# Transformer decoder layer: differential attention, memory attention, and mixture-of-experts feed-forward

A Trainium2 kernel in raw Bass, and a series of changes to it. Each change is traced through the code, then its result is given.

Each engine runs its own stream in one block, and semaphores order the streams; `filled` and `drained` count the jobs of each PSUM bank. After the attention parts, PE's `serve` handles one expert per call: it multiplies 64 gathered token slots in `x_e` by the up pieces into `banks[0:2]`, ACT and DVE form the gated hidden values, and PE applies the down pieces and, in the next call or after the last one, scatters the result into `acc`, which is banks 4 to 7. SP loads six pieces per expert into twelve slots and reuses a slot after `pieces_used`, `up_done` or `down_done` has counted its last read. DVE's `choose` writes the selection `pick` for the next expert, and PE's `gather` uses it to bring that expert's tokens into `banks[3]`. For the first expert the tokens are gathered in two halves into `banks[3]` and `banks[7]`, `take_tokens` copies them to `x_e`, and `start_sum` then opens the sums in banks 4 to 7 with the scaled residual.

## The inputs

The reference program's inputs, by name, type and shape:

~~~text
x: float32 [1, 256, 1024]
mem: float32 [1, 256, 1024]
w_in: float32 [1, 1024, 3072]
diff_lambda_q1: float32 [1, 64]
diff_lambda_k1: float32 [1, 64]
diff_lambda_q2: float32 [1, 64]
diff_lambda_k2: float32 [1, 64]
diff_subln_g: float32 [1, 128]
w_mix_out: float32 [1, 1024, 1024]
ln1_g: float32 [1, 1024]
ln1_b: float32 [1, 1024]
mem_ln_g: float32 [1024]
mem_ln_b: float32 [1024]
w_mem_q: float32 [1, 1024, 1024]
w_mem_kv: float32 [1, 1024, 2048]
w_mem_o: float32 [1, 1024, 1024]
ln2_g: float32 [1, 1024]
ln2_b: float32 [1, 1024]
w_router: float32 [1, 1024, 32]
b_router: float32 [1, 32]
w_mlp1: float32 [1, 32, 1024, 2048]
b_mlp1: float32 [1, 32, 2048]
w_mlp2: float32 [1, 32, 1024, 1024]
b_mlp2: float32 [1, 32, 1024]
ln3_g: float32 [1, 1024]
ln3_b: float32 [1, 1024]
~~~

## The kernel

This version passes the check below. Parts that the changes do not touch are left out, as marked.

~~~python
from contextlib import ExitStack
import math
import numpy as np
import concourse.bass as bass
from concourse import mybir
F32 = mybir.dt.float32
F32R = mybir.dt.float32r
BF16 = mybir.dt.bfloat16
I32 = mybir.dt.int32
ALU = mybir.AluOpType
ACT = mybir.ActivationFunctionType
AX = mybir.AxisListType
ds = bass.ds
P = 128
D = 1024
S = 256
NT = S // P
KC = D // P
HD = 64
MAPS = 16
GROUP = 4
SEG = 3 * P
SCALE = HD ** -0.5
MEM_HEADS = 4
MEM_SCALE = (D // MEM_HEADS) ** -0.5
ROT = 8
E = 32
TOPK = 4
SLOTS = 64
FF = 1024
LIMIT = 7.0
SW_ALPHA = 1.702
EPS = 1e-5
ALPHA = 2.0 ** 0.25
LAMBDA_INIT = 0.2
BIG = 1e30
PIECES = 6
UP_PIECES = 4
NSLOT = 2 * PIECES
PLACE = [0, 2, 4, 6, 8, 12, 10, 14, 18, 16, 20, 22]
EARLY = {12: [0], 33: [1], 38: [2], 42: [3], 57: [4]}
UNITS = 4
RAW = 8
SPLIT = 6
BY_TILE = [(t, q) for t in range(NT) for q in range(2)]
BY_HALF = [(t, q) for q in range(2) for t in range(NT)]
C_ID, C_IOTA, C_HOT, C_MASK, C_COS, C_SIN, C_TRI = 0, 128, 192, 225, 609, 625, 641
C_KEPT, C_TRIG_END, C_END = 225, 641, 769
BLOCKS = [("in", b) for b in range(6)] + [("kv", 2), ("kv", 3), ("out", 0), ("out", 1), ("kv", 0), ("kv", 1),
                                          ("q", 0), ("q", 1), ("o", 0), ("o", 1)]
def shape_constants():
    c = np.zeros((P, C_END), np.float32)
    row, col = np.arange(P)[:, None], np.arange(P)[None, :]
    c[:, C_ID:C_ID + P] = row == col
    causal = np.where(col <= row, 0.0, -BIG)
# ... lines 56 to 60 left out
    inv = (np.float32(500000.0) ** (-np.arange(0, 2 * ROT, 2, dtype=np.float32) / np.float32(2 * ROT))).astype(np.float32)
    ang = np.arange(S, dtype=np.float32)[:, None] * inv[None, :]
    for t in range(NT):
        c[:, C_COS + ROT * t:C_COS + ROT * (t + 1)] = np.cos(ang[P * t:P * (t + 1)])
# ... lines 65 to 105 left out
def decoder_layer(nc, a):
# ... lines 107 to 109 left out
    with ExitStack() as ctx:
        def sb(name, shape, dt=F32):
            return ctx.enter_context(nc.sbuf_tensor(name, shape, dt))
        def sem(name):
            return ctx.enter_context(nc.semaphore(name))
        banks = [ctx.enter_context(nc.psum_tensor(f"bank{i}", [P, 512], F32)) for i in range(8)]
# ... lines 116 to 153 left out
        def at_place(name, shape, dt, place, skip=0):
            return nc.alloc_sbuf_tensor_at(name, shape, dt, offset=ring_at + 8192 * place + skip)
# ... lines 156 to 173 left out
        def in_place(name, shape, dt, place):
            size = math.prod(shape[1:]) * (2 if dt == BF16 else 4)
            at = filled_to.get(place, 0)
            filled_to[place] = at + size
            assert at + size <= 8192
            return at_place(name, shape, dt, place, at)
# ... lines 180 to 231 left out
        hot_ready, hot_used = sem("hot_ready"), sem("hot_used")
        pick_ready, pick_w_ready = sem("pick_ready"), sem("pick_w_ready")
        gathered, x_e_ready = sem("gathered"), sem("x_e_ready")
        up_done, up_read = sem("up_done"), sem("up_read")
        glu_ready, sig_ready, act_ready, hid_ready = sem("glu_ready"), sem("sig_ready"), sem("act_ready"), sem("hid_ready")
# ... lines 237 to 240 left out
        out_written = sem("out_written")
        def bank_for(pe, *name):
            b, n = plan[name]
            if n:
                pe.wait_ge(drained[b], n)
            return banks[b]
        def filled_by(*name):
            return filled[plan[name][0]]
        def drained_by(*name):
            return drained[plan[name][0]]
        def wait_filled(eng, *name):
            b, n = plan[name]
            eng.wait_ge(filled[b], n + 1)
            return banks[b]
        def wait_drained(eng, *name):
            b, n = plan[name]
            eng.wait_ge(drained[b], n + 1)
# ... lines 258 to 260 left out
        def wait_unit_used(eng, u):
            blk, q = u // UNITS, u % UNITS
            if q < UNITS - 1:
                eng.wait_ge(unit_used, (UNITS - 1) * blk + q + 1)
            else:
                wait_filled(eng, *last_job[blk])
        def expert_src(e, k):
            if k < UP_PIECES:
                r = 2 * P * k
                return a["w_mlp1"][0, ds(e, 1), r:r + 2 * P, :].rearrange("a (p c) n -> p (a c n)", c=2)
            r = 4 * P * (k - UP_PIECES)
            return a["w_mlp2"][0, ds(e, 1), r:r + 4 * P, :].rearrange("a (p c) n -> p (a c n)", c=4)
        def slot(k):
            return ring[:, PLACE[k]:PLACE[k] + 2, :].rearrange("p a n -> p (a n)")
        def take_part(eng, part, t):
            src = rest[:, t, :] if part else h[:, t, :]
            eng.tensor_tensor(rest[:, t, :], src, h_parts[:, t, part, :], ALU.subtract).then_inc(rest_ready[t], 1)
        block = ctx.enter_context(nc.Block())
        @block.sync
        def _(sp):
            def load_unit(u):
                tensor, cb = BLOCKS[u // UNITS]
                q = u % UNITS
                src = w_dram[tensor][256 * q:256 * (q + 1), 512 * cb:512 * (cb + 1)]
                sp.dma_start(w_raw[:, u % RAW, :, :], src.rearrange("(c p) n -> p c n", c=2)).then_inc(unit_in[u % RAW], 16)
            def row(ap):
                return ap.broadcast_to([P, ap.shape[1]])
            def load_gains(gain, bias):
                sp.dma_start(gb[:, 0, :], row(gain)).then_inc(gb_in, 16)
                sp.dma_start(gb[:, 1, :], row(bias)).then_inc(gb_in, 16)
# ... lines 291 to 350 left out
            def load(e, k, at):
                sp.dma_start(slot(at), expert_src(e, k)).then_inc(piece_in[at], 16)
            def wait_piece_used(before, k):
                if k == UP_PIECES - 1:
                    sp.wait_ge(up_done, before + 1)
                elif k == PIECES - 1:
                    sp.wait_ge(down_done, before + 1)
                else:
                    sp.wait_ge(pieces_used, before * (PIECES - 2) + (k + 1 if k < UP_PIECES else k))
            def prefetch(slots):
                for at in slots:
                    free_slot(at)
                    load(at // PIECES, at % PIECES, at)
            for u in range(RAW, UNITS * len(BLOCKS)):
                wait_unit_used(sp, u - RAW)
                load_unit(u)
                if u == 33:
                    sp.wait_ge(ln_ready, 4)
                    load_gains(a["ln1_g"], a["ln1_b"])
                if u == 42:
                    wait_filled(sp, "oT", 1, 1)
                    for i in range(3):
                        sp.dma_start(bias_f[E * i:E * (i + 1), :], a["b_mlp1"][0]).then_inc(bias_in, 16)
                if u == 56:
                    sp.wait_ge(ln_ready, 8)
                    load_gains(a["ln2_g"], a["ln2_b"])
                prefetch(EARLY[u] if u in EARLY else [])
            prefetch(range(5, NSLOT - 1))
            def load_expert(e, before, parity, pieces=range(PIECES)):
                for k in pieces:
                    wait_piece_used(before, k)
                    load(e, k, PIECES * parity + k)
            load_expert(2, 0, 0, range(3))
            prefetch([NSLOT - 1])
            load_expert(2, 0, 0, range(3, PIECES))
            load_expert(3, 1, 1)
            with sp.Fori(1, E // 2 - 1) as i:
                for parity in range(2):
                    load_expert(sp.snap(2 * i + parity + 2), sp.snap(2 * i + parity), parity)
            sp.wait_ge(sweeps_ready, 1)
            sweeps = sp.value_load(sweeps_i[0:1, 0:1], min_val=1, max_val=S // SLOTS)
            with sp.If(sweeps > 1):
                with sp.Fori(0, sp.snap(sweeps - 1)) as s:
                    with sp.Fori(0, E // 2) as i:
                        for parity in range(2):
                            load_expert(sp.snap(2 * i + parity), sp.snap(s * E + 2 * i + (E - 2 + parity)), parity)
            sp.wait_ge(up_done, sp.snap(sweeps * E))
            for i, name in enumerate(("ln3_g", "ln3_b")):
                sp.dma_start(last_gb[:, i, :], row(a[name])).then_inc(last_gb_in, 16)
            for t in range(NT):
                for q in range(2):
                    sp.wait_ge(ln_ready, 12 + 2 * t + q + 1)
                    sp.dma_start(a["out"][0, P * t:P * (t + 1), 512 * q:512 * (q + 1)],
                                 result[:, t, 512 * q:512 * (q + 1)]).then_inc(out_written, 16)
            sp.wait_ge(out_written, 16 * 2 * NT)
        @block.gpsimd
        def _(pool):
            steps = [0]
            def step(ins):
                steps[0] += 1
                ins.then_inc(pool_step, 1)
                pool.wait_ge(pool_step, steps[0])
            step(pool.memset(half[:, :], -0.5))
            def inverse_root(n):
                pool.wait_ge(var_ready, n + 1)
                pool.tensor_tensor(ln_s[:, n, 1:2], ln_s[:, n, 0:1], half[:, 0:1], ALU.pow).then_inc(rstd_ready, 1)
# ... lines 417 to 423 left out
        def _(pe):
            def turn_rows(name, src, t, q):
                b = bank_for(pe, name, t, q)
                for j in range(4):
                    c = 4 * q + j
                    last = pe.transpose(b[:, P * j:P * (j + 1)], src[:, t, P * c:P * (c + 1)], ident)
                last.then_inc(filled_by(name, t, q), 1)
            def turned_rows(name):
                def before(c):
                    if c % 4 == 0:
                        for t in range(NT):
                            wait_drained(pe, name, t, c // 4)
                return before
            def three_passes(out, stationary, moving, start, stop):
                pe.matmul(out, stationary[0], moving[0], start=start, stop=False)
                pe.matmul(out, stationary[1], moving[0], start=False, stop=False)
                return pe.matmul(out, stationary[0], moving[1], start=False, stop=stop)
            def weights(u, c, cols):
                return [w_high[:, (u + 2) % SPLIT, c % 2, cols], w_low[:, u % RAW, c % 2, cols]]
            def project_rows(blk, act_, names, before=None, by_tile=False, between=None):
                b = [bank_for(pe, *names[t]) for t in range(NT)]
                for tiles in ([[0], [1]] if by_tile else [[0, 1]]):
                    for c in range(KC):
                        u = UNITS * blk + c // 2
                        if tiles[0] == 0:
                            if c % 2 == 0:
                                pe.wait_ge(low_ready, u + 1)
                            if before:
                                before(c)
                        if tiles[0] and between:
                            between(c)
                        for t in tiles:
                            mm = three_passes(b[t][:, :], [act_[:, part, c, P * t:P * (t + 1)] for part in range(2)],
                                              weights(u, c, slice(0, 512)), c == 0, c == KC - 1)
                            if c == KC - 1:
                                mm.then_inc(filled_by(*names[t]), 1)
                        if c % 2 and c < KC - 1 and tiles[-1] == NT - 1:
                            mm.then_inc(unit_used, 1)
            def project_cols(blk, act_, name, cb, before=None):
                b = [bank_for(pe, name, cb, j) for j in range(4)]
                for c in range(KC):
                    u = UNITS * blk + c // 2
                    if c % 2 == 0:
                        pe.wait_ge(low_ready, u + 1)
                    if before:
                        before(c)
                    for j in range(4):
                        mm = three_passes(b[j][:, 0:S], weights(u, c, slice(P * j, P * (j + 1))),
                                          [act_[:, part, c, :] for part in range(2)], c == 0, c == KC - 1)
                        if c == KC - 1:
                            mm.then_inc(filled_by(name, cb, j), 1)
                    if c % 2 and c < KC - 1:
                        mm.then_inc(unit_used, 1)
            def turn_heads(kind, index):
                pe.wait_ge(roped, index + 1)
                for t in range(NT):
                    b = bank_for(pe, "T" + kind, t)
                    for j in range(4):
                        last = pe.transpose(b[:, P * j:P * (j + 1)], qk_raw[:, t, index % 2, P * j:P * (j + 1)], ident)
                    last.then_inc(filled_by("T" + kind, t), 1)
            def score_pair(m):
                b = [bank_for(pe, "S", m + i) for i in range(2)]
                rows = [slice(HD * i, HD * (i + 1)) for i in range(2)]
                j = m % 8 // 2
                for i in range(2):
                    pe.matmul(b[i][:, P:SEG], qT[rows[i], j, P:S], kT[rows[i], j, :], start=True, stop=True)
                for i in range(2):
                    pe.matmul(b[i][:, 0:P], qT[rows[i], j, 0:P], kT[rows[i], j, 0:P], start=True, stop=True)\
                        .then_inc(filled_by("S", m + i), 1)
            def probs_at(j):
                return (j // 2, 2 * (j % 2)) if j < 4 else (2 + (j - 4) // 4, (j - 4) % 4)
            def turn_probs(j):
                g, i = probs_at(j)
                if j < 4:
                    pe.wait_ge(mixed, g + 1)
                else:
                    pe.wait_ge(exp_ready, g + 1)
                b = bank_for(pe, "TA", j)
                for n in range(3):
                    last = pe.transpose(b[:, P * n:P * (n + 1)], scores[:, g % 2, i, P * n:P * (n + 1)], ident)
                last.then_inc(filled_by("TA", j), 1)
            def weigh(j):
                wait_drained(pe, "TA", j)
                b = bank_for(pe, "PV", j)
                w = P if j < 4 else HD
                col = P * j if j < 4 else 512 + HD * (j - 4)
                at = aT[:, j % GROUP, :]
                pe.matmul(b[:, 0:w], at[:, 0:P], v[:, 0, col:col + w], start=True, stop=True)
                pe.matmul(b[:, P:P + w], at[:, P:2 * P], v[:, 0, col:col + w], start=True, stop=False)
                pe.matmul(b[:, P:P + w], at[:, 2 * P:3 * P], v[:, 1, col:col + w], start=False, stop=True)\
                    .then_inc(filled_by("PV", j), 1)
            def turn_x(q):
                for t in range(NT):
                    pe.wait_ge(x_in[2 * q + t], 16)
                    turn_rows("xT", h, t, q)
            def other_half_of_x(c):
                if c == 2:
                    turn_x(1)
                turned_rows("xT")(c)
            turn_x(0)
            for i, kind in enumerate(("dq", "dk", "dv")):
                project_rows(i, left, ((kind, 0), (kind, 1)), other_half_of_x if i == 0 else None)
            b = bank_for(pe, "cs")
            pe.wait_ge(sums_ready, 1)
            pe.matmul(b[:, 0:2 * E], router_b[:, 0:P // E, :].rearrange("p c n -> p (c n)"),
                      router_sums[:, :, :].rearrange("p a n -> p (a n)"), start=True, stop=True)\
                .then_inc(filled_by("cs"), 1)
            turn_heads("dq", 0)
# ... lines 532 to 573 left out
            project_rows(8, left, (("mix", 0, 0), ("mix", 0, 1)), turned_rows("oT"))
            project_rows(9, left, (("mix", 1, 0), ("mix", 1, 1)), by_tile=True)
            project_cols(10, left_m, "kmT", 0)
            for t in range(NT):
# ... lines 578 to 581 left out
            def turn_mem_probs(hd):
                pe.wait_ge(pm_ready, hd + 1)
                b = bank_for(pe, "TP", hd)
                for mt in range(2):
                    for t in range(NT):
# ... lines 587 to 589 left out
            def weigh_mem(hd):
                wait_drained(pe, "TP", hd)
                b = bank_for(pe, "PM", hd)
                for i in range(2):
                    c = 2 * hd + i
# ... lines 595 to 598 left out
            for cb in range(2):
                project_cols(12 + cb, left, "qmT", cb, turned_rows("h1T") if cb == 0 else None)
                if cb == 1:
                    turn_mem_probs(0)
# ... lines 603 to 606 left out
                for hd in (2 * cb, 2 * cb + 1):
                    b = bank_for(pe, "MS", hd)
                    for t in range(NT):
                        for i in range(2):
# ... lines 611 to 622 left out
            def mem_outputs(c):
                if c % 2 == 0:
                    wait_drained(pe, "PM", c // 2)
            project_rows(14, left_o, (("mo", 0, 0), ("mo", 0, 1)), mem_outputs)
            def turn_sums(t, q):
                wait_drained(pe, "mo", q, t)
                turn_rows("rT", h, t, q)
            def between(c):
                if c == 2:
                    turn_sums(0, 0)
                    turn_sums(1, 0)
                elif c == 5:
                    turn_sums(0, 1)
            def logits(t, chunks):
                b = bank_for(pe, "lg", t)
                for c in chunks:
                    if c % 4 == 0:
# ... lines 640 to 644 left out
            def start_sum(t):
                for g in range(2):
                    b = bank_for(pe, "Y", t, g)
                    mm = pe.matmul(b[:, :], diag[:, :], h[:, t, 512 * g:512 * (g + 1)], start=True, stop=False)
                return mm
            def gather_first(t, q):
                for c in range(4 * q, 4 * q + 4):
                    at = 2 * P * (c // 2) + c % 2
                    mm = pe.matmul(banks[3 + 4 * q][:, SLOTS * c:SLOTS * (c + 1)], h[:, t, at:at + 2 * P - 1:2],
                                   pick_first[:, t, :], start=(t == 0 and c % 4 == 0), stop=(t == 1 and c % 4 == 3))
                return mm
            project_rows(15, left_o, (("mo", 1, 0), ("mo", 1, 1)), by_tile=True, between=between)
            logits(0, range(0, 2))
            turn_sums(1, 1)
            logits(0, range(2, KC))
            logits(1, range(KC))
            b = bank_for(pe, "rank", 0)
            pe.wait_ge(mask_ready, 1)
            pe.matmul(b[:, 0:E], tri_b[:, :], mask_b[:, 0, :], start=True, stop=True).then_inc(filled_by("rank", 0), 1)
            pe.wait_ge(drained[3], bank_jobs[3])
            pe.wait_ge(first_ready, 1)
            pe.wait_ge(ln_ready, 10)
            gather_first(0, 0)
            b = bank_for(pe, "rank", 1)
            pe.wait_ge(mask_ready, 3)
            pe.matmul(b[:, 0:E], ones_b[:, :], mask_b[:, 0, :], start=True, stop=False)
            pe.matmul(b[:, 0:E], tri_b[:, :], mask_b[:, 1, :], start=False, stop=True)
            pe.matmul(b[:, E:2 * E], ones_b[:, :], mask_b[:, 0, :], start=True, stop=False)
            pe.matmul(b[:, E:2 * E], ones_b[:, :], mask_b[:, 1, :], start=False, stop=True)\
                .then_inc(filled_by("rank", 1), 1)
            bank_for(pe, "Y", 1, 1)
            gather_first(0, 1)
            pe.wait_ge(first_ready, 2)
            pe.wait_ge(ln_ready, 11)
            gather_first(1, 0).then_inc(first_half, 1)
            pe.wait_ge(ln_ready, 12)
            gather_first(1, 1).then_inc(gathered, 1)
            up, ty, xg = banks[0:2], banks[2], banks[3]
            acc = [[banks[4 + 2 * t + g] for g in range(2)] for t in range(NT)]
            for i in range(3):
                pe.wait_ge(drained[i], bank_jobs[i])
            def gather():
                for c in range(KC):
                    for n in range(6):
                        t, part = n // 3, n % 3
                        at = 2 * P * (c // 2) + c % 2
                        mm = pe.matmul(xg[:, SLOTS * c:SLOTS * (c + 1)], h_parts[:, t, part, at:at + 2 * P - 1:2],
                                       pick[:, t, :], start=(n == 0), stop=(n == 5))
                mm.then_inc(gathered, 1)
            def scatter(last):
                for t in range(NT):
                    for g in range(2):
                        rows = slice(64 * g, 64 * g + SLOTS)
                        mm = pe.matmul(acc[t][g][:, :], back[rows, t, :], y_e[rows, :], start=False, stop=last)
                        if last:
                            mm.then_inc(all_added, 1)
                if not last:
                    mm.then_inc(scattered, 1)
            def add_down_bias():
                pe.wait_ge(wt_ready, 1)
                for t in range(NT):
                    mm = pe.transpose(ty[0:E, P * t:P * (t + 1)], wt[:, t, 0:E], ident)
                mm.then_inc(wt_turned, 1)
                pe.wait_ge(wtT_ready, 1)
                pe.wait_ge(b2_in, 16)
                for t in range(NT):
                    for g in range(2):
                        mm = pe.matmul(acc[t][g][:, :], wtT[:, P * t:P * (t + 1)], b2[:, 512 * g:512 * (g + 1)],
                                       start=False, stop=False)
                mm.then_inc(scattered, 1)
            def exchange(now, before):
                pe.wait_ge(pick_w_ready, now)
                if before is not None:
                    pe.wait_ge(y_ready, before)
                for t in range(NT):
                    mm = pe.transpose(ty[:, P * t:P * (t + 1)], pick_w[:, t, :], ident)
                mm.then_inc(turned, 1)
                if before is not None:
                    pe.wait_ge(back_ready, before)
                    scatter(False)
            def gather_next(now):
                pe.wait_ge(pick_ready, now)
                gather()
            def serve(now, before, piece, first=False, gather_early=False):
                pe.wait_ge(hot_ready, now)
                pe.wait_ge(up_read, now)
                for n in range(2):
                    for g in range(2):
                        col = 1024 * g + 512 * n
                        mm = pe.matmul(up[n][64 * g:64 * g + SLOTS, :], hot[:, :], bias_parts[:, col:col + 512],
                                       start=True, stop=False)
                mm.then_inc(hot_used, 1)
                pe.wait_ge(x_half_ready if first else x_e_ready, now)
                for k in range(KC):
                    if k % 2 == 0:
                        at = piece(k // 2)
                    if first and k == 4:
                        pe.wait_ge(x_e_ready, 1)
                    for n in range(2):
                        for g in range(2):
                            col = 2048 * (k % 2) + 1024 * g + 512 * n
                            mm = pe.matmul(up[n][64 * g:64 * g + SLOTS, :], x_e[:, k, :],
                                           slot(at)[:, col:col + 512], start=False, stop=(k == KC - 1))
                    if k % 2:
                        mm.then_inc(pieces_used if k < KC - 1 else up_done, 1)
                    if first and k == 5:
                        for t in range(NT):
                            mm = start_sum(t)
                        mm.then_inc(sum_started, 1)
                        add_down_bias()
                    if k == 0 and gather_early:
                        gather_next(now)
                exchange(now, before)
                if not gather_early:
                    if first:
                        for t in range(NT):
                            pe.wait_ge(part_ready[t], 3)
                    gather_next(now)
                pe.wait_ge(hid_ready, now)
                pe.wait_ge(back_ready, now)
                for q in range(4):
                    mm = pe.transpose(ty[:, P * q:P * (q + 1)], glu[:, q:512:4], ident)
                mm.then_inc(hid_turned, 1)
                pe.wait_ge(hidT_ready, now)
                for u in range(2):
                    at = piece(UP_PIECES + u)
                    for c in range(4):
                        for g in range(2):
                            mm = pe.matmul(ty[64 * g:64 * g + SLOTS, :],
                                           hidT[:, P * c + 64 * u:P * c + 64 * u + SLOTS],
                                           slot(at)[:, D * c + 512 * g:D * c + 512 * (g + 1)],
                                           start=(u == 0 and c == 0), stop=(u == 1 and c == 3))
                    mm.then_inc(pieces_used if u == 0 else down_done, 1)
            def piece_of(parity, loads):
                def piece(k):
                    pe.wait_ge(piece_in[PIECES * parity + k], loads)
                    return PIECES * parity + k
                return piece
            serve(1, None, piece_of(0, 16), first=True)
            serve(2, 1, piece_of(1, 16))
            with pe.Fori(1, E // 2 - 1) as i:
                for parity in range(2):
                    before = pe.snap(2 * i + parity)
                    serve(pe.snap(before + 1), before, piece_of(parity, pe.snap(16 * i + 16)))
            serve(E - 1, E - 2, piece_of(0, 8 * E))
            serve(E, E - 1, piece_of(1, 8 * E), gather_early=True)
            pe.wait_ge(sweeps_ready, 1)
            sweeps = pe.value_load(sweeps_i[0:1, 0:1], min_val=1, max_val=S // SLOTS)
            with pe.If(sweeps > 1):
                with pe.Fori(1, sweeps) as s:
                    with pe.Fori(0, E // 2) as i:
                        for parity in range(2):
                            before = pe.snap(s * E + 2 * i + parity)
                            serve(pe.snap(before + 1), before,
                                  piece_of(parity, pe.snap(s * (8 * E) + 16 * i + 16)))
            served = pe.snap(sweeps * E)
            pe.wait_ge(y_ready, served)
            pe.wait_ge(back_ready, served)
            scatter(True)
        @block.scalar
        def _(act):
            def bias_part(i):
                if i == 0:
                    act.wait_ge(bias_in, 16 * 3)
                else:
                    act.wait_ge(bias_rest, i)
                rows = slice(0, 96 - E * i)
                act.activation(bias_parts[rows, :], bias_f[rows, :], ACT.Copy)\
                    .then_inc(bias_cast if i < 2 else bias_split, 1)
            def copy_rows(name, dst, tiles):
                for t, q in tiles:
                    b = wait_filled(act, name, t, q)
                    act.activation(dst[:, 4 * q:4 * q + 4, P * t:P * (t + 1)],
                                   b[:, :].rearrange("p (c n) -> p c n", c=4), ACT.Copy).then_inc(drained_by(name, t, q), 1)
            units = [0]
            def split(count):
                for _ in range(count):
                    u = units[0]
                    units[0] += 1
                    act.wait_ge(unit_in[u % RAW], 16 * (u // RAW + 1))
                    if u >= SPLIT:
                        wait_unit_used(act, u - SPLIT)
                    act.activation(w_high[:, (u + 2) % SPLIT], w_raw[:, u % RAW], ACT.Copy).then_inc(high_ready, 1)
            def split_rows(name, dst, tiles):
                for t, q in tiles:
                    b = wait_filled(act, name, t, q)
                    act.activation(dst[:, 0, 4 * q:4 * q + 4, P * t:P * (t + 1)],
                                   b[:, :].rearrange("p (c n) -> p c n", c=4), ACT.Copy).then_inc(left_high, 1)
            def copy_to(dst, *name):
                b = wait_filled(act, *name)
                act.activation(dst, b[:, 0:512], ACT.Copy).then_inc(drained_by(*name), 1)
            def copy_heads(kind):
                for t in range(NT):
                    b = wait_filled(act, "T" + kind, t)
                    src = b[:, :].rearrange("p (j n) -> p j n", j=4)
                    to = qT if kind[1] == "q" else kT
                    act.activation(to[:, :, P * t:P * (t + 1)], src, ACT.Copy).then_inc(drained_by("T" + kind, t), 1)
# ... lines 842 to 849 left out
            def copy_probs(j):
                b = wait_filled(act, "TA", j)
                if j >= GROUP:
                    wait_filled(act, "PV", j - GROUP)
                act.activation(aT[:, j % GROUP, :], b[:, 0:SEG], ACT.Copy).then_inc(drained_by("TA", j), 1)
            def copy_raw(index, kind):
                for t in range(NT):
                    copy_to(qk_raw[:, t, index, :], kind, t)
            def copy_cols(name, cb, dst):
                for j in range(4):
                    b = wait_filled(act, name, cb, j)
                    act.activation(dst[:, 4 * cb + j, :], b[:, 0:S], ACT.Copy).then_inc(drained_by(name, cb, j), 1)
            def split_pair(hd):
                b = wait_filled(act, "PM", hd)
                act.activation(left_o[:, 0, 2 * hd:2 * hd + 2, :], b[:, :].rearrange("p (c n) -> p c n", c=2), ACT.Copy)\
                    .then_inc(left_high, 1)
# ... lines 866 to 901 left out
            def copy_vm(cb):
                for t in range(NT):
                    copy_to(vm[:, t, 512 * cb:512 * (cb + 1)], "vm", cb, t)
# ... lines 905 to 939 left out
            def copy_mem_probs(hd):
                copy_to(pm[:, hd, :, :].rearrange("p t n -> p (t n)"), "TP", hd)
# ... lines 942 to 954 left out
            def h_part(part, t):
# ... lines 956 to 960 left out
                act.activation(h_parts[:, t, part, :], rest[:, t, :] if part else h[:, t, :], ACT.Copy)\
                    .then_inc(part_ready[t], 1)
            def take_tokens(q=None):
                chunks = slice(0, KC) if q is None else slice(4 * q, 4 * q + 4)
                act.activation(x_e[:, chunks, :], banks[7 if q else 3][:, :].rearrange("p (c n) -> p c n", c=KC)[:, chunks, :], ACT.Copy)\
                    .then_inc(x_half_ready if q == 0 else x_e_ready, 1)
            h_part(0, 0)
            act.wait_ge(first_half, 1)
# ... lines 969 to 984 left out
            with act.Fori(0, sweeps) as s:
                with act.Fori(0, E) as e:
                    now = act.snap(s * E + e + 1)
                    nxt = act.snap(now + 1)
                    act.wait_ge(glu_ready, now)
                    act.activation(sig, glu, ACT.Sigmoid, scale=SW_ALPHA).then_inc(sig_ready, 1)
                    act.wait_ge(gathered, nxt)
                    take_tokens()
                    act.wait_ge(hid_turned, now)
                    act.activation(hidT, banks[2][:, :], ACT.Copy).then_inc(hidT_ready, 1)
                    act.wait_ge(down_done, now)
                    act.activation(y_e[:, :], banks[2][:, :], ACT.Copy).then_inc(y_ready, 1)
        @block.vector
        def _(dve):
            steps = [0]
            def step(ins):
                steps[0] += 1
                ins.then_inc(dve_step, 1)
                dve.wait_ge(dve_step, steps[0])
            def copy_rows(name, dst, tiles):
                for t, q in tiles:
                    b = wait_filled(dve, name, t, q)
                    dve.tensor_copy(dst[:, 4 * q:4 * q + 4, P * t:P * (t + 1)],
                                    b[:, :].rearrange("p (c n) -> p c n", c=4)).then_inc(drained_by(name, t, q), 1)
# ... lines 1009 to 1016 left out
            def low_part(dst, src, high, *name):
                turns[0] += 1
                dve.wait_ge(left_high, turns[0])
                dve.tensor_tensor(dst, src, high.bitcast(F32), ALU.subtract).then_inc(drained_by(*name), 1)
            def split_rows(name, dst, tiles):
                for t, q in tiles:
                    b = wait_filled(dve, name, t, q)
                    at = (slice(4 * q, 4 * q + 4), slice(P * t, P * (t + 1)))
                    low_part(dst[:, 1, at[0], at[1]], b[:, :].rearrange("p (c n) -> p c n", c=4),
                             dst[:, 0, at[0], at[1]], name, t, q)
            def half_stats(n, q, src):
                return dve.bn_stats(stats[:, n % 2, q, :], src)
            def variance(n):
                step(dve.bn_aggr(mv_ln[:, n, :], stats[:, n % 2, :, :].rearrange("p a b -> p (a b)")))
                dve.tensor_scalar(ln_s[:, n, 0:1], mv_ln[:, n, 1:2], EPS, None, ALU.add).then_inc(var_ready, 1)
            def apply_norm(n, x, src, gb=gb):
                halves = [slice(0, 512), slice(512, D)]
# ... lines 1034 to 1040 left out
            def centre(t, q):
                x = h[:, t, 512 * q:512 * (q + 1)]
                wait_filled(dve, "rT", t, q)
                step(dve.scalar_tensor_tensor(out=x, in0=x, scalar=mv_ln[:, 4 + t, 0:1], in1=gb[:, 0, 512 * q:512 * (q + 1)],
                                              op0=ALU.subtract, op1=ALU.mult))
            def stretch(t, q):
                x = h[:, t, 512 * q:512 * (q + 1)]
                dve.wait_ge(rstd_ready, 4 + t + 1)
                dve.scalar_tensor_tensor(out=x, in0=x, scalar=ln_s[:, 4 + t, 1:2], in1=gb[:, 1, 512 * q:512 * (q + 1)],
                                         op0=ALU.mult, op1=ALU.add).then_inc(ln_ready, 1)
            def token_logits(t):
# ... lines 1052 to 1058 left out
                step(dve.max(best[:, t, :], lg[:, t, :]))
                dve.tensor_scalar(small[:, t:t + 1], best[:, t, 0:1], -1.0, None, ALU.mult).then_inc(best_ready, 1)
                step(dve.memset(best[:, t, TOPK:8], 3e38))
                step(dve.match_replace(route[:, 0, t, :], best[:, t, :], lg[:, t, :], -BIG))
# ... lines 1063 to 1074 left out
            def choose_first(t):
                dve.tensor_scalar(pick_first[:, t, :], iota, pos[:, t, 0:1], None, ALU.is_equal).then_inc(first_ready, 1)
            def residual(name, cb, t):
                b = wait_filled(dve, name, cb, t)
                x = h[:, t, 512 * cb:512 * (cb + 1)]
                dve.scalar_tensor_tensor(out=x, in0=x, scalar=ALPHA, in1=b[:, :], op0=ALU.mult, op1=ALU.add)\
                    .then_inc(drained_by(name, cb, t), 1)
            def first_halves(n, name):
                for t in range(NT):
                    residual(name, 0, t)
                for t in range(NT):
                    wait_drained(dve, name, 0, t)
                    half_stats(n + t, 0, h[:, t, 0:512])
# ... lines 1088 to 1108 left out
            def mask_group(g):
# ... lines 1110 to 1117 left out
                step(dve.tensor_reduce(top_max[:, g, 1, :], scores[:, g % 2, :, P:SEG], AX.X, ALU.max))
                dve.tensor_scalar(top_max[:, g], top_max[:, g], -SCALE, None, ALU.mult).then_inc(max_ready, 1)
            def invert(g):
                dve.wait_ge(exp_ready, g + 1)
                step(dve.reciprocal(recips[:, g], sums[:, g]))
            def mix_group(g):
                invert(g)
                r1 = recips[:, g].rearrange("p t (j c) -> p t j c", c=2)[:, :, :, 1]
                step(dve.tensor_scalar(r1, r1, lam[:, 4:5], None, ALU.mult))
                parts = [(i, t, slice(0, P) if t == 0 else slice(P, SEG)) for i in (0, 2) for t in range(NT)]
                for i, t, at in parts:
# ... lines 1129 to 1153 left out
            dve.memset(ones_b[:, :], 1.0)
            dve.tensor_scalar(diag[:, :], ident, ALPHA, None, ALU.mult).then_inc(diag_ready, 1)
            dve.wait_ge(router_in, 16 * 4)
            gains = [cols2[:, i, :].rearrange("p (c a) -> p c a", a=1).broadcast_to([P, KC, E]) for i in range(2)]
# ... lines 1158 to 1228 left out
            def bias_left(i):
                dve.wait_ge(bias_cast, i + 1)
                rows = slice(0, 64 - E * i)
                dve.tensor_tensor(bias_f[rows, :], bias_f[rows, :], bias_parts[rows, :], ALU.subtract)\
                    .then_inc(bias_rest, 1)
# ... lines 1234 to 1257 left out
            def choose(e):
                for t in range(NT):
                    last = dve.tensor_scalar(pick[:, t, :], iota, pos[:, t, ds(e, 1)], None, ALU.is_equal)
                last.then_inc(pick_ready, 1)
            def choose_weighted(e):
                twice = iota.rearrange("p (a n) -> p a n", a=1).broadcast_to([P, 2, SLOTS])
                for t in range(NT):
                    last = dve.tensor_scalar(pick_w[:, t, :].rearrange("p (a n) -> p a n", a=2), twice, pos[:, t, ds(e, 1)],
                                             wt[:, t, ds(e, 1)], ALU.is_equal, ALU.mult)
                last.then_inc(pick_w_ready, 1)
            def mark(e):
                dve.tensor_copy(hot[:, :], const[0:96, ds(C_HOT + e, 1)].broadcast_to([96, SLOTS])).then_inc(hot_ready, 1)
# ... lines 1270 to 1322 left out
            with dve.Fori(0, sweeps) as s:
                with dve.Fori(0, E) as e:
                    now = dve.snap(s * E + e + 1)
                    nxt = dve.snap(now + 1)
                    dve.wait_ge(gathered, now)
                    choose(e + 1)
                    dve.wait_ge(up_done, now)
                    for n in range(2):
                        hid = banks[n][:, :].rearrange("p (j c) -> p j c", c=2)
# ... lines 1332 to 1336 left out
                    last.then_inc(up_read, 1)
                    dve.wait_ge(up_read, nxt)
                    dve.scalar_tensor_tensor(out=lin, in0=lin, scalar=1.0, in1=glu, op0=ALU.add, op1=ALU.mult)\
                        .then_inc(act_ready, 1)
                    dve.wait_ge(act_ready, now)
                    dve.wait_ge(sig_ready, now)
                    dve.tensor_tensor(glu, lin, sig, ALU.mult).then_inc(hid_ready, 1)
                    dve.wait_ge(turned, now)
                    dve.wait_ge(scattered, now)
                    dve.tensor_copy(back[:, :, :], banks[2][:, 0:S].rearrange("p (t n) -> p t n", t=NT))\
                        .then_inc(back_ready, 1)
                    choose_weighted(e + 1)
                    dve.wait_ge(hot_used, now)
                    mark(e + 1)
                dve.wait_ge(pick_w_ready, s * E + E + 1)
                dve.tensor_scalar(pos[:, :, :], pos[:, :, :], -float(SLOTS), None, ALU.add).then_inc(pos_moved, 1)
                dve.wait_ge(pos_moved, s + 1)
            for t in range(NT):
# ... lines 1355 to 1361 left out
_INS = ["x", "mem", "w_in", "diff_lambda_q1", "diff_lambda_k1", "diff_lambda_q2", "diff_lambda_k2", "diff_subln_g",
        "w_mix_out", "ln1_g", "ln1_b", "mem_ln_g", "mem_ln_b", "w_mem_q", "w_mem_kv", "w_mem_o", "ln2_g", "ln2_b",
        "w_router", "b_router", "w_mlp1", "b_mlp1", "w_mlp2", "b_mlp2", "ln3_g", "ln3_b"]
def kernel(**inputs):
# ... lines 1366 to 1369 left out
    for name in _INS:
# ... lines 1371 to 1374 left out
        args[name] = nc.dram_tensor(f"in_{name}", x.shape, mybir.dt.from_np(x.dtype), kind="ExternalInput").ap()
    for name in ("ln2_g", "ln2_b"):
        cols = np.ascontiguousarray(np.asarray(inputs[name])[0].reshape(KC, P).T)
        arrays[f"in_{name}_cols"] = cols
        args[name + "_cols"] = nc.dram_tensor(f"in_{name}_cols", cols.shape, F32, kind="ExternalInput").ap()
    c = shape_constants()
    arrays["in_const"] = c
    args["const"] = nc.dram_tensor("in_const", c.shape, F32, kind="ExternalInput").ap()
    args["out"] = nc.dram_tensor("out", (1, S, D), F32, kind="ExternalOutput").ap()
# ... lines 1384 to 1386 left out
~~~

## The check

Each version is built for the chip and then run in the instruction-level simulator with its race detector on. The run must end, and the outputs must be finite and agree with the reference within bounds. A version can fail by a data race (a PSUM bank conflict among them), a semaphore race, a deadlock, NaN or inf, wrong values, a read of memory that it has not written, or a refusal by the build. The simulator fills memory that was never written with NaN and refuses most reads of bytes that still belong to an earlier tile.

## Change 1, to the kernel above

~~~diff
--- before.py
+++ after.py
@@ -380,9 +380,9 @@
                 for k in pieces:
                     wait_piece_used(before, k)
                     load(e, k, PIECES * parity + k)
-            load_expert(2, 0, 0, range(3))
+            load_expert(2, 0, 0, range(1))
             prefetch([NSLOT - 1])
-            load_expert(2, 0, 0, range(3, PIECES))
+            load_expert(2, 0, 0, range(1, PIECES))
             load_expert(3, 1, 1)
             with sp.Fori(1, E // 2 - 1) as i:
                 for parity in range(2):
@@ -722,10 +722,10 @@
                 if before is not None:
                     pe.wait_ge(back_ready, before)
                     scatter(False)
-            def gather_next(now):
-                pe.wait_ge(pick_ready, now)
+            def gather_next(nxt):
+                pe.wait_ge(pick_ready, nxt)
                 gather()
-            def serve(now, before, piece, first=False, gather_early=False):
+            def serve(now, nxt, before, piece, first=False, gather_early=False):
                 pe.wait_ge(hot_ready, now)
                 pe.wait_ge(up_read, now)
                 for n in range(2):
@@ -747,7 +747,8 @@
                                            slot(at)[:, col:col + 512], start=False, stop=(k == KC - 1))
                     if k % 2:
                         mm.then_inc(pieces_used if k < KC - 1 else up_done, 1)
-                    if first and k == 5:
+                    if first and k == 1:
+                        pe.wait_ge(x_e_ready, 1)
                         for t in range(NT):
                             mm = start_sum(t)
                         mm.then_inc(sum_started, 1)
@@ -780,14 +781,14 @@
                     pe.wait_ge(piece_in[PIECES * parity + k], loads)
                     return PIECES * parity + k
                 return piece
-            serve(1, None, piece_of(0, 16), first=True)
-            serve(2, 1, piece_of(1, 16))
+            serve(1, 2, None, piece_of(0, 16), first=True)
+            serve(2, 3, 1, piece_of(1, 16))
             with pe.Fori(1, E // 2 - 1) as i:
                 for parity in range(2):
                     before = pe.snap(2 * i + parity)
-                    serve(pe.snap(before + 1), before, piece_of(parity, pe.snap(16 * i + 16)))
-            serve(E - 1, E - 2, piece_of(0, 8 * E))
-            serve(E, E - 1, piece_of(1, 8 * E), gather_early=True)
+                    serve(pe.snap(before + 1), pe.snap(before + 2), before, piece_of(parity, pe.snap(16 * i + 16)))
+            serve(E - 1, E, E - 2, piece_of(0, 8 * E))
+            serve(E, E + 1, E - 1, piece_of(1, 8 * E), gather_early=True)
             pe.wait_ge(sweeps_ready, 1)
             sweeps = pe.value_load(sweeps_i[0:1, 0:1], min_val=1, max_val=S // SLOTS)
             with pe.If(sweeps > 1):
@@ -795,7 +796,7 @@
                     with pe.Fori(0, E // 2) as i:
                         for parity in range(2):
                             before = pe.snap(s * E + 2 * i + parity)
-                            serve(pe.snap(before + 1), before,
+                            serve(pe.snap(before + 1), pe.snap(before + 2), before,
                                   piece_of(parity, pe.snap(s * (8 * E) + 16 * i + 16)))
             served = pe.snap(sweeps * E)
             pe.wait_ge(y_ready, served)
~~~

The change moves `start_sum` and `add_down_bias` in the first `serve` from `k == 5` to `k == 1` behind a wait on `x_e_ready`, issues the `NSLOT - 1` prefetch after one piece instead of three, and adds a `nxt` parameter. Two things are to be checked: whether `take_tokens` has finished reading `banks[7]` before `start_sum` writes it, and whether every wait ahead of `prefetch([NSLOT - 1])` can be met.

`gather_first` puts chunks 4 to 7 into `banks[7]`, and `take_tokens` with `q == 1` reads them on ACT and adds to `x_e_ready`; `q == 0` adds to `x_half_ready`. The loop's `take_tokens()` stands behind `act.wait_ge(gathered, nxt)` with `nxt` = 2, a count that `gather()` gives only after the `k` loop. A count of 1 at `k == 1` is therefore the `banks[7]` copy. The Trainium skill, page "PSUM — Partial Sum Buffer", says an attached increment fires on completion, so the read is over before `start_sum` is issued.

`load_expert(2, 0, 0, range(1))` waits for `pieces_used` 1. PE attaches that to the last matmul of `k == 1`, ahead of the moved block, and needs only slot 0 for it. The first `serve` reads slots 0 to 5, all issued earlier; slot 11 is piece 5 of expert 1, read in `serve(2, 3, 1, ...)`.

Both calls still say `gather_next(now)`, so the renamed parameter carries the same `pick_ready` count. Every wait ahead of the prefetch is met. The waits of the moved block now come ahead of `pieces_used` at `k == 3` and 5; in the printed lines only SP waits for that count, before expert loads that feed none of them.

Verdict: it passes the check.

Result: the version passed the check.

## Change 2, on top of change 1

~~~diff
--- before.py
+++ after.py
@@ -380,9 +380,9 @@
                 for k in pieces:
                     wait_piece_used(before, k)
                     load(e, k, PIECES * parity + k)
-            load_expert(2, 0, 0, range(1))
+            load_expert(2, 0, 0, range(3))
             prefetch([NSLOT - 1])
-            load_expert(2, 0, 0, range(1, PIECES))
+            load_expert(2, 0, 0, range(3, PIECES))
             load_expert(3, 1, 1)
             with sp.Fori(1, E // 2 - 1) as i:
                 for parity in range(2):
@@ -722,8 +722,8 @@
                 if before is not None:
                     pe.wait_ge(back_ready, before)
                     scatter(False)
-            def gather_next(nxt):
-                pe.wait_ge(pick_ready, nxt)
+            def gather_next(now):
+                pe.wait_ge(pick_ready, now)
                 gather()
             def serve(now, nxt, before, piece, first=False, gather_early=False):
                 pe.wait_ge(hot_ready, now)
@@ -738,8 +738,6 @@
                 for k in range(KC):
                     if k % 2 == 0:
                         at = piece(k // 2)
-                    if first and k == 4:
-                        pe.wait_ge(x_e_ready, 1)
                     for n in range(2):
                         for g in range(2):
                             col = 2048 * (k % 2) + 1024 * g + 512 * n
~~~

The change restores the three-piece load before `prefetch([NSLOT - 1])`, names the parameter of `gather_next` `now` again, and removes the wait on `x_e_ready` at `k == 4`. Two things are to be checked: whether the second half of `x_e` is written before the matmuls from `k == 4` read it, and whether the pieces that `serve` needs arrive under the restored load order.

With `q == 1`, `take_tokens` writes chunks 4 to 7 of `x_e` and adds one to `x_e_ready`. The matmuls of step `k` read `x_e[:, k, :]`. `pe.wait_ge(x_e_ready, 1)` at the end of `k == 1` precedes every matmul of `k == 2` to 7 in PE's stream. The count of 1 cannot come from the loop's `take_tokens()`, which waits for `gathered` 2, given by `gather()` after the `k` loop. The wait at `k == 4` asked for the same count again, so chunks 4 to 7 stay covered.

The first `serve` reads slots 0 to 5, which `EARLY` and `prefetch(range(5, NSLOT - 1))` issue before any `load_expert`. The three restored loads wait for `pieces_used` 1, 2 and 3, attached by that `serve` at `k == 1`, 3 and 5. Slot 11 follows them and is read in `serve(2, 3, 1, ...)` behind `piece_in[11]` at 16. Slots 0 to 5 reach 32 through expert 2's loads, the count that the third `serve` waits for. Each piece has its load and its wait.

Verdict: it passes the check.

Result: the version passed the check.

## Change 3, on top of change 1

~~~diff
--- before.py
+++ after.py
@@ -738,8 +738,6 @@
                 for k in range(KC):
                     if k % 2 == 0:
                         at = piece(k // 2)
-                    if first and k == 4:
-                        pe.wait_ge(x_e_ready, 1)
                     for n in range(2):
                         for g in range(2):
                             col = 2048 * (k % 2) + 1024 * g + 512 * n
~~~

The change removes the wait on `x_e_ready` that the first `serve` makes at `k == 4`, leaving the one at `k == 1`. Two things are to be checked: whether an earlier wait on PE covers the second half of `x_e` before the matmuls from `k == 4` read it, and whether `start_sum` writes `banks[7]` only after `take_tokens` has read it.

The matmuls of `k == 0` to 3 read chunks 0 to 3 of `x_e` behind `x_half_ready`. Chunks 4 to 7 come from `take_tokens` with `q == 1`, which adds to `x_e_ready`. PE waits for `x_e_ready` 1 at the end of `k == 1`, and the matmuls of `k == 4` to 7 stand behind that wait in the same stream. The loop's `take_tokens()` cannot supply this count, because it waits for `gathered` 2 and the second increment is on `gather()`, issued after the `k` loop. The earlier wait covers the second half.

`start_sum` follows the same wait directly: `pe.wait_ge(x_e_ready, 1)`, then the loop over `t`. ACT's read of `banks[7]` is the instruction that carries the increment, and the Trainium skill, page "PSUM — Partial Sum Buffer", states that such an increment fires on completion. The loop's `take_tokens()` has `q` as `None`, so `banks[7 if q else 3]` is `banks[3]` and does not return to bank 7. PE's write to `banks[7]` comes after the read.

Verdict: it passes the check.

Result: the version passed the check.

## Change 4, on top of change 2

~~~diff
--- before.py
+++ after.py
@@ -380,9 +380,9 @@
                 for k in pieces:
                     wait_piece_used(before, k)
                     load(e, k, PIECES * parity + k)
-            load_expert(2, 0, 0, range(3))
+            load_expert(2, 0, 0, range(1))
             prefetch([NSLOT - 1])
-            load_expert(2, 0, 0, range(3, PIECES))
+            load_expert(2, 0, 0, range(1, PIECES))
             load_expert(3, 1, 1)
             with sp.Fori(1, E // 2 - 1) as i:
                 for parity in range(2):
@@ -758,7 +758,7 @@
                     if first:
                         for t in range(NT):
                             pe.wait_ge(part_ready[t], 3)
-                    gather_next(now)
+                    gather_next(nxt)
                 pe.wait_ge(hid_ready, now)
                 pe.wait_ge(back_ready, now)
                 for q in range(4):
~~~

The change makes the later `gather_next` call in `serve` pass `nxt` instead of `now`, and issues `prefetch([NSLOT - 1])` after one piece of expert 2 instead of three. Two things are to be checked: whether slot `NSLOT - 1` is free and loaded in time under the new order, and whether `pick_ready` can reach `nxt` without the `gathered` increment that follows this wait.

`load_expert(2, 0, 0, range(1))` waits for `pieces_used` 1, attached to PE's matmul of `k == 1` in the first `serve`. Slot 11 is piece 5 of expert 1, and `serve(1, 2, None, ...)` reads only slots 0 to 5. No wait of PE up to its gather rests on that load, so this order does not stop PE there.

The first `serve` has `now` = 1, `nxt` = 2 and `gather_early` false, so `gather_next(nxt)` runs `pe.wait_ge(pick_ready, now)` with the value 2. On DVE, iteration `e` = 0 waits for `gathered` 1, given by `gather_first(1, 1)`, and `choose(1)` raises `pick_ready` to 1. This is the `pick` for the next expert. The second increment is in `choose(2)`, behind `dve.wait_ge(gathered, now)` with 2.

`gathered` becomes 2 only through `mm.then_inc(gathered, 1)` in `gather()`, which PE issues after its wait. PE needs `pick_ready` 2, DVE needs `gathered` 2 first, and ACT stands at `act.wait_ge(gathered, nxt)` with 2. The counts stay at 1 and 1, and the circle is closed.

Verdict: it deadlocks.

Result: the version deadlocked.

~~~text
DeadlockException: Deadlock detected!
simulate(): machine quiescent with 45 timeline(s) still parked — deadlock:
  core 0 I-2213: parked on DeviceAcquire { device: Engine { engine: PE, component: WAIT_STAGE }, role: OTHER, parts: DeviceParts { mask: 65535, mode: 0 } }
  core 0 I-2213: parked on SemWait { wait: SyncWait { sync_type: semaphore, id: 196, ant_name: Some("pick_ready"), wait_mode: sem_ge_imm, wait_value: Some(2), wait_reg: None }, receive_overhead_ns: 29 }
  core 0 I-2214: parked on DeviceAcquire { device: Engine { engine: PE, component: WAIT_STAGE }, role: OTHER, parts: DeviceParts { mask: 65535, mode: 0 } }
  core 0 I-2215: parked on DeviceAcquire { device: Engine { engine: PE, component: WAIT_STAGE }, role: OTHER, parts: DeviceParts { mask: 65535, mode: 0 } }
[cut]
~~~
